# Overlap of the first token half's normalisation and transposes with the tail of the output projection, and an earlier split of the second FFN weight block

A Trainium2 kernel in raw Bass, reviewed for correctness before it was run.

## The reference

~~~python
import math
import jax, jax.numpy as jnp
from jax import lax
import numpy as np
D_MODEL = 2048
BATCH = 1
SEQ = 256
DEPTH = 1
MEM_LEN = 256
EPS = 1e-6
NSA_HEADS = 8
NSA_KV_GROUPS = 2
NSA_HPG = NSA_HEADS // NSA_KV_GROUPS
HEAD_DIM = 128
CMP_BLOCK = 32
CMP_STRIDE = 16
CMP_HIDDEN = 256
SEL_BLOCK = 64
SEL_TOPK = 16
SEL_LOCAL = 2
FORCE_SCORE = 1e4
WINDOW = 512
WIN_QBLOCK = 128
SEL_QCHUNK = 32
RET_HEADS = 4
RET_QK_DIM = 128
RET_V_DIM = 256
RET_CHUNK = 128
MEM_HEADS = 4
MEM_HEAD_DIM = 256
REL_BUCKETS = 32
REL_MAX_DIST = 128
D_FF = 5632
CONV_WIDTH = 3
NSA_Q = NSA_HEADS * HEAD_DIM
NSA_KV = 3 * 2 * NSA_KV_GROUPS * HEAD_DIM
NSA_GATES = 3 * NSA_HEADS
RET_QK = RET_HEADS * RET_QK_DIM
RET_V = RET_HEADS * RET_V_DIM
MEM_Q = MEM_HEADS * MEM_HEAD_DIM
N_BRANCH = 3
BRANCH_GATES = N_BRANCH * D_MODEL
SPLITS = (NSA_Q, NSA_KV, NSA_GATES, RET_QK, RET_QK, RET_V, RET_V, MEM_Q, BRANCH_GATES)
IN_COLS = NSA_Q + NSA_KV + NSA_GATES + 2 * RET_QK + 2 * RET_V + MEM_Q + BRANCH_GATES
kernel_name = 'hybrid_nsa_retention_memory_block'
def rmsnorm(x, g):
    xf = x.astype(jnp.float32)
    y = xf * lax.rsqrt(jnp.mean(xf * xf, axis=-1, keepdims=True) + EPS)
    return (y * g.astype(jnp.float32)).astype(x.dtype)
def t5_bucket(rel):
    n = jnp.maximum(rel, 0)
    max_exact = REL_BUCKETS // 2
    nf = jnp.maximum(n, 1).astype(jnp.float32)
    large = max_exact + (jnp.log(nf / max_exact) / math.log(REL_MAX_DIST / max_exact)
                         * (REL_BUCKETS - max_exact)).astype(jnp.int32)
    large = jnp.minimum(large, REL_BUCKETS - 1)
    return jnp.where(n < max_exact, n, large)
def masked_softmax(s, mask):
    s = jnp.where(mask, s.astype(jnp.float32), -1e30)
    m = jnp.max(s, axis=-1, keepdims=True)
    p = jnp.where(mask, jnp.exp(s - m), 0.0)
    return p / jnp.maximum(jnp.sum(p, axis=-1, keepdims=True), 1e-30)
def nsa_attention(q, kv, gates, tbl, pe_k, w1_k, w2_k, pe_v, w1_v, w2_v):
    B, G, Hg, S, dh = q.shape
    scale = dh ** -0.5
    t_pos = jnp.arange(S)
    k_c, v_c = kv[0, 0], kv[0, 1]
    k_s, v_s = kv[1, 0], kv[1, 1]
    k_w, v_w = kv[2, 0], kv[2, 1]
    n_cmp = (S - CMP_BLOCK) // CMP_STRIDE + 1
    starts = jnp.arange(n_cmp) * CMP_STRIDE
    tok = starts[:, None] + jnp.arange(CMP_BLOCK)[None, :]
    def compress(t, pe, w1, w2):
        blocks = t[:, :, tok] + pe
        flat = blocks.reshape(B, G, n_cmp, CMP_BLOCK * dh)
        return jax.nn.silu(flat @ w1) @ w2
    kc = compress(k_c, pe_k, w1_k, w2_k)
    vc = compress(v_c, pe_v, w1_v, w2_v)
    rel_c = t_pos[:, None] - (starts + CMP_BLOCK - 1)[None, :]
    s_cmp = jnp.einsum('bghsd,bgnd->bghsn', q, kc) * scale + tbl[:, :, t5_bucket(rel_c)]
    p_cmp = masked_softmax(s_cmp, rel_c >= 0)
    o_cmp = jnp.einsum('bghsn,bgnd->bghsd', p_cmp.astype(vc.dtype), vc)
    n_sel = S // SEL_BLOCK
    top_k = min(SEL_TOPK, n_sel)
    blk_start = jnp.arange(n_sel) * SEL_BLOCK
    overlap = ((starts[:, None] < blk_start[None, :] + SEL_BLOCK)
               & (starts[:, None] + CMP_BLOCK > blk_start[None, :])).astype(jnp.float32)
    imp = jnp.einsum('bghsn,nj->bgsj', p_cmp, overlap)
    cur = (t_pos // SEL_BLOCK)[:, None]
    jb = jnp.arange(n_sel)[None, :]
    forced = (jb == 0) | ((cur - jb >= 0) & (cur - jb < SEL_LOCAL))
    imp = jnp.where(forced, FORCE_SCORE, imp)
    imp = jnp.where(jb <= cur, imp, -1.0)
    _, sel_idx = lax.top_k(imp, top_k)
    n_ch = S // SEL_QCHUNK
    L = top_k * SEL_BLOCK
    q_ch = jnp.moveaxis(q.reshape(B, G, Hg, n_ch, SEL_QCHUNK, dh), 3, 0)
    idx_ch = jnp.moveaxis(sel_idx.reshape(B, G, n_ch, SEL_QCHUNK, top_k), 2, 0)
    offs = jnp.arange(SEL_BLOCK)
    g_i = jnp.arange(G)[None, :, None, None, None]
    h_i = jnp.arange(Hg)[None, None, :, None, None]
    gather = jax.vmap(jax.vmap(lambda src, ix: src[ix]))
    def sel_chunk(args):
        qc, ic, c0 = args
        t = c0 * SEL_QCHUNK + jnp.arange(SEL_QCHUNK)
        pos = (ic[..., None] * SEL_BLOCK + offs).reshape(B, G, SEL_QCHUNK, L)
        ks = gather(k_s, pos)
        vs = gather(v_s, pos)
        rel = t[None, None, :, None] - pos
        bias = tbl[g_i, h_i, t5_bucket(rel)[:, :, None]]
        s = jnp.einsum('bghcd,bgcld->bghcl', qc, ks) * scale + bias
        p = masked_softmax(s, (rel >= 0)[:, :, None])
        return jnp.einsum('bghcl,bgcld->bghcd', p.astype(vs.dtype), vs)
    o_sel = lax.map(sel_chunk, (q_ch, idx_ch, jnp.arange(n_ch)))
    o_sel = jnp.moveaxis(o_sel, 0, 3).reshape(B, G, Hg, S, dh)
    nqb = S // WIN_QBLOCK
    span = WINDOW + WIN_QBLOCK
    kpad = jnp.pad(k_w, ((0, 0), (0, 0), (WINDOW, 0), (0, 0)))
    vpad = jnp.pad(v_w, ((0, 0), (0, 0), (WINDOW, 0), (0, 0)))
    q_wb = jnp.moveaxis(q.reshape(B, G, Hg, nqb, WIN_QBLOCK, dh), 3, 0)
    a = jnp.arange(WIN_QBLOCK)[:, None]
    c = jnp.arange(span)[None, :]
    rel_w = WINDOW + a - c
    bias_w = tbl[:, :, t5_bucket(rel_w)]
    band = (rel_w >= 0) & (rel_w < WINDOW)
    def win_block(args):
        qb, i = args
        kb = lax.dynamic_slice_in_dim(kpad, i * WIN_QBLOCK, span, axis=2)
        vb = lax.dynamic_slice_in_dim(vpad, i * WIN_QBLOCK, span, axis=2)
        valid = band & (i * WIN_QBLOCK - WINDOW + c >= 0)
        s = jnp.einsum('bghqd,bgkd->bghqk', qb, kb) * scale + bias_w
        p = masked_softmax(s, valid)
        return jnp.einsum('bghqk,bgkd->bghqd', p.astype(vb.dtype), vb)
    o_win = lax.map(win_block, (q_wb, jnp.arange(nqb)))
    o_win = jnp.moveaxis(o_win, 0, 3).reshape(B, G, Hg, S, dh)
    o = gates[0] * o_cmp + gates[1] * o_sel + gates[2] * o_win
    return o.transpose(0, 3, 1, 2, 4).reshape(B, S, G * Hg * dh)
def rotate_half(x, cos, sin):
    x1, x2 = jnp.split(x, 2, axis=-1)
    return jnp.concatenate([x1 * cos - x2 * sin, x2 * cos + x1 * sin], axis=-1)
def retention(q, k, v):
    B, H, S, dk = q.shape
    dv = v.shape[-1]
    q = q.astype(jnp.float32)
    k = k.astype(jnp.float32)
    v = v.astype(jnp.float32)
    theta = 1.0 / (10000.0 ** jnp.linspace(0.0, 1.0, dk // 2, dtype=jnp.float32))
    ang = jnp.arange(S, dtype=jnp.float32)[:, None] * theta[None, :]
    cos, sin = jnp.cos(ang), jnp.sin(ang)
    q = rotate_half(q, cos, sin)
    k = rotate_half(k, cos, sin) * (dk ** -0.5)
    gamma = 1.0 - jnp.exp2(-5.0 - jnp.arange(H, dtype=jnp.float32))
    log_g = jnp.log(gamma)
    C = RET_CHUNK
    n = S // C
    j = jnp.arange(C, dtype=jnp.float32)
    diff = j[:, None] - j[None, :]
    dmat = jnp.where(diff >= 0, jnp.exp(jnp.maximum(diff, 0.0)[None] * log_g[:, None, None]), 0.0)
    xi = jnp.exp((j + 1.0)[None, :] * log_g[:, None])
    zeta = jnp.exp((C - 1.0 - j)[None, :] * log_g[:, None])
    g_chunk = jnp.exp(C * log_g)
    def to_chunks(t):
        return jnp.moveaxis(t.reshape(B, H, n, C, t.shape[-1]), 2, 0)
    def step(R, inp):
        qi, ki, vi = inp
        inner = jnp.einsum('bhid,bhmd->bhim', qi, ki) * dmat
        o = (jnp.einsum('bhim,bhme->bhie', inner, vi)
             + jnp.einsum('bhid,bhde->bhie', qi, R) * xi[:, :, None])
        R = R * g_chunk[:, None, None] + jnp.einsum('bhmd,bhme->bhde', ki * zeta[:, :, None], vi)
        return R, o
    R0 = jnp.zeros((B, H, dk, dv), jnp.float32)
    _, o = lax.scan(step, R0, (to_chunks(q), to_chunks(k), to_chunks(v)))
    o = jnp.moveaxis(o, 0, 2).reshape(B, H, S, dv)
    mu = jnp.mean(o, axis=-1, keepdims=True)
    var = jnp.mean(jnp.square(o - mu), axis=-1, keepdims=True)
    o = (o - mu) * lax.rsqrt(var + EPS)
    return o.transpose(0, 2, 1, 3).reshape(B, S, H * dv)
def memory_attention(mq, mk, mv):
    scale = mq.shape[-1] ** -0.5
    s = jnp.einsum('bshd,bmhd->bhsm', mq, mk).astype(jnp.float32) * scale
    p = jax.nn.softmax(s, axis=-1)
    o = jnp.einsum('bhsm,bmhd->bshd', p.astype(mv.dtype), mv)
    return o.reshape(mq.shape[0], mq.shape[1], -1)
def causal_dwconv(u, w, b):
    S = u.shape[1]
    up = jnp.pad(u, ((0, 0), (CONV_WIDTH - 1, 0), (0, 0)))
    y = b
    for kk in range(CONV_WIDTH):
        y = y + w[kk] * up[:, kk:kk + S]
    return y
def setup_inputs(seed: int = 0) -> dict:
    key = jax.random.key(seed)
    ks = jax.random.split(key, 26)
    f32 = jnp.float32
    def nrm(k, shape, scale):
        return jax.random.normal(k, shape, f32) * scale
    def gain(k):
        return 1.0 + 0.05 * jax.random.normal(k, (DEPTH, D_MODEL), f32)
    flat_cmp = CMP_BLOCK * HEAD_DIM
    return {
        'x': nrm(ks[0], (BATCH, SEQ, D_MODEL), 1.0),
        'mem': nrm(ks[1], (BATCH, MEM_LEN, D_MODEL), 1.0),
        'w_in': nrm(ks[2], (DEPTH, D_MODEL, IN_COLS), D_MODEL ** -0.5),
        'cmp_pe_k': nrm(ks[3], (DEPTH, CMP_BLOCK, HEAD_DIM), 0.5),
        'cmp_w1_k': nrm(ks[4], (DEPTH, flat_cmp, CMP_HIDDEN), flat_cmp ** -0.5),
        'cmp_w2_k': nrm(ks[5], (DEPTH, CMP_HIDDEN, HEAD_DIM), CMP_HIDDEN ** -0.5),
        'cmp_pe_v': nrm(ks[6], (DEPTH, CMP_BLOCK, HEAD_DIM), 0.5),
        'cmp_w1_v': nrm(ks[7], (DEPTH, flat_cmp, CMP_HIDDEN), flat_cmp ** -0.5),
        'cmp_w2_v': nrm(ks[8], (DEPTH, CMP_HIDDEN, HEAD_DIM), CMP_HIDDEN ** -0.5),
        'rel_bias': nrm(ks[9], (REL_BUCKETS, NSA_HEADS), 0.5),
        'w_mem_kv': nrm(ks[10], (DEPTH, D_MODEL, 2 * MEM_Q), D_MODEL ** -0.5),
        'w_br_nsa': nrm(ks[11], (DEPTH, NSA_Q, D_MODEL), NSA_Q ** -0.5),
        'w_br_ret': nrm(ks[12], (DEPTH, RET_V, D_MODEL), RET_V ** -0.5),
        'w_br_mem': nrm(ks[13], (DEPTH, MEM_Q, D_MODEL), MEM_Q ** -0.5),
        'w_o': nrm(ks[14], (DEPTH, D_MODEL, D_MODEL), D_MODEL ** -0.5),
        'w_up': nrm(ks[15], (DEPTH, D_MODEL, 2 * D_FF), D_MODEL ** -0.5),
        'conv_w': nrm(ks[16], (DEPTH, CONV_WIDTH, 2 * D_FF), CONV_WIDTH ** -0.5),
        'conv_b': nrm(ks[17], (DEPTH, 2 * D_FF), 0.01),
        'w_down': nrm(ks[18], (DEPTH, D_FF, D_MODEL), D_FF ** -0.5),
        'g_pre_mix': gain(ks[19]),
        'g_post_mix': gain(ks[20]),
        'g_mem': gain(ks[21]),
        'g_pre_ffn': gain(ks[22]),
        'g_post_ffn': gain(ks[23]),
    }
def reference(x, mem, w_in, cmp_pe_k, cmp_w1_k, cmp_w2_k, cmp_pe_v, cmp_w1_v, cmp_w2_v,
              rel_bias, w_mem_kv, w_br_nsa, w_br_ret, w_br_mem, w_o, w_up, conv_w, conv_b,
              w_down, g_pre_mix, g_post_mix, g_mem, g_pre_ffn, g_post_ffn):
    B, S, D = x.shape
    M = mem.shape[1]
    G, Hg, dh = NSA_KV_GROUPS, NSA_HPG, HEAD_DIM
    pts = np.cumsum(np.array(SPLITS))[:-1].tolist()
    tbl = rel_bias.T.reshape(G, Hg, REL_BUCKETS)
    for l in range(DEPTH):
        h = rmsnorm(x, g_pre_mix[l])
        proj = h @ w_in[l]
        nq, nkv, ngate, rq, rk, rv, rg, mq, bg = jnp.split(proj, pts, axis=-1)
        q_a = nq.reshape(B, S, G, Hg, dh).transpose(0, 2, 3, 1, 4)
        kv_a = nkv.reshape(B, S, 3, 2, G, dh).transpose(2, 3, 0, 4, 1, 5)
        gate_a = jax.nn.sigmoid(ngate.reshape(B, S, 3, G, Hg)).transpose(2, 0, 3, 4, 1)[..., None]
        y_a = nsa_attention(q_a, kv_a, gate_a.astype(x.dtype), tbl,
                            cmp_pe_k[l], cmp_w1_k[l], cmp_w2_k[l],
                            cmp_pe_v[l], cmp_w1_v[l], cmp_w2_v[l])
        q_r = rq.reshape(B, S, RET_HEADS, RET_QK_DIM).transpose(0, 2, 1, 3)
        k_r = rk.reshape(B, S, RET_HEADS, RET_QK_DIM).transpose(0, 2, 1, 3)
        v_r = rv.reshape(B, S, RET_HEADS, RET_V_DIM).transpose(0, 2, 1, 3)
        y_b = (retention(q_r, k_r, v_r).astype(x.dtype) * jax.nn.silu(rg))
        mem_n = rmsnorm(mem, g_mem[l])
        mkv = (mem_n @ w_mem_kv[l]).reshape(B, M, 2, MEM_HEADS, MEM_HEAD_DIM)
        y_c = memory_attention(mq.reshape(B, S, MEM_HEADS, MEM_HEAD_DIM),
                               mkv[:, :, 0], mkv[:, :, 1])
        bgate = jax.nn.sigmoid(bg.reshape(B, S, N_BRANCH, D))
        merged = (bgate[:, :, 0] * (y_a @ w_br_nsa[l])
                  + bgate[:, :, 1] * (y_b @ w_br_ret[l])
                  + bgate[:, :, 2] * (y_c @ w_br_mem[l]))
        x = x + rmsnorm(merged @ w_o[l], g_post_mix[l])
        h2 = rmsnorm(x, g_pre_ffn[l])
        u = causal_dwconv(h2 @ w_up[l], conv_w[l], conv_b[l])
        u_gate, u_val = jnp.split(u, 2, axis=-1)
        f = (jax.nn.gelu(u_gate, approximate=True) * u_val) @ w_down[l]
        x = x + rmsnorm(f, g_post_ffn[l])
    return x
_drawn_inputs = setup_inputs
def setup_inputs(seed=0):
    import zlib
    import numpy as np
    out = dict(_drawn_inputs(seed))
    spreads = {}
    factors = {'conv_b': 7.031,
     'g_mem': 5.878,
     'cmp_pe_k': 8.0,
     'cmp_w1_k': 5.173,
     'cmp_w2_k': 5.051,
     'rel_bias': 3.609}
    for name, (base, spread) in spreads.items():
        noise = np.random.default_rng([zlib.crc32(name.encode()), seed]).standard_normal(out[name].shape)
        drawn = base * np.exp(spread * noise) if base else spread * noise
        out[name] = __import__('jax').numpy.asarray(drawn.astype(out[name].dtype))
    for name, factor in factors.items():
        out[name] = (out[name] * factor).astype(out[name].dtype)
    return out
~~~

## The kernel before

This version passed the check below.

Parts that the change does not touch are left out, as marked.

~~~python
import math
from contextlib import ExitStack
import numpy as np
import concourse.bass as bass
from concourse import mybir
F32 = mybir.dt.float32
F32R = mybir.dt.float32r
ACT = mybir.ActivationFunctionType
ALU = mybir.AluOpType
AX = mybir.AxisListType
P = 128
S = 256
D = 2048
KT = D // P
TT = S // P
GW = 256
CK = 4
EPS = 1e-6
HEADS, GROUPS, DH = 8, 2, 128
HPG = HEADS // GROUPS
COPIES = 128 // HEADS
CB, CS = 32, 16
NC = (S - CB) // CS + 1
NC0 = (P - CB) // CS + 1
RH, RDK = 4, 128
MH, MD = 4, 256
FF = 5632
BUCKETS, MAXD = 32, 128
MASKED = -1e30
REL = 384
STEPS = FF // 512
C_NQ = 0
C_KV = 1024
C_NG = C_KV + 1536
C_RQ = C_NG + 24
C_RK = C_RQ + 512
C_RV = C_RK + 512
C_RG = C_RV + 1024
C_MQ = C_RG + 1024
C_BG = C_MQ + 1024
PHASES = [("mq", 4, 4), ("mk", 4, 4), ("mv", 4, 2), ("nq", 4, 4), ("kv0", 3, 3), ("mix", 7, 3),
# ... lines 42 to 49 left out
MIX = [("cmp", 0), ("kv", 0), ("cmp", 1), ("kv", 1), ("cmp", 2), ("cmp", 3), ("kv", 2)]
A_X, A_M = 0, 4096
A_MQ, A_MK, A_MV = 0, 2048, 4096
A_NQ = 6144
A_KC, A_VC, A_KS, A_VS, A_KW, A_VW = (8192 + 512 * n for n in range(6))
A_RQ, A_RK, A_RSW, A_RV, A_RG = 0, 1024, 2048, 4096, 6144
A_MERGED, A_GATE, A_SQ = 0, 8192, 8192
NSA_P = [(768, NC0), (0, P), (P, P), (768 + NC0, NC), (2 * P, S), (2 * P + S, S)]
W_P, W_PT, W_CT, W_QS = 0, 792, 1560, 1816
W_MP, W_MPT, W_MS, W_MVS = 0, 512, 1024, 1536
W_QR, W_RT, W_IN, W_YB = 0, 512, 1024, 1408
W_RGT = 2048
W_RB, W_ROW = 1408, 1536
W_RD, W_ONE, W_RX, W_RM = 512, 896, 2304, 2048
W_SIG, W_HID, W_HT = 0, 0, 1024
W_Y, W_PROD, W_TMP = 0, 1024, 0
# ... lines 66 to 68 left out
A_U, A_UB = 8192, 9216
UP_PAIRS = ((0, 1), (6, 7))
OUT_PARTS = [(0, 0, 1024), (0, 1024, 1024), (1, 0, 512), (1, 512, 512), (1, 1024, 512), (1, 1536, 512)]
NSA_LINKS = 11
PAIRS = ((0, 1), (2, 7))
DOWN_PAIRS = ((2, 3), (4, 5))
LAST_BANKS = ((0, 1, 6, 7), (2, 3, 4, 5))
NSA_BEFORE, NSA_AFTER = (0, 1, 2), (3,)
# ... lines 77 to 93 left out
def build(nc, x, w_in, cmp_w1_k, cmp_w2_k, cmp_w1_v, cmp_w2_v, rel_bias,
# ... lines 95 to 97 left out
    with ctx:
        def sb(name, shape, dt=F32):
            return ctx.enter_context(nc.sbuf_tensor(name, shape, dt))
        def sem(name):
            return ctx.enter_context(nc.semaphore(name))
# ... lines 103 to 125 left out
        ps = [ctx.enter_context(nc.psum_tensor(f"bank{i}", [P, 512], F32)) for i in range(8)]
# ... lines 127 to 137 left out
        s_half, s_neg, s_pad, s_one = sem("half_const"), sem("masked_row"), sem("pads_zero"), sem("ones")
        s_ssq, s_sq, s_var, s_rstd = sem("squares"), sem("group_squares"), sem("mean_square"), sem("rstd")
        s_fs, s_fold, s_col = sem("feature_squares"), sem("squares_folded"), sem("token_sums")
        s_rd, s_rt = sem("token_rstd_diagonal"), sem("rstd_rows")
# ... lines 142 to 148 left out
        m_qst, m_vst, m_s, m_nm, m_ex, m_p, m_t, m_te, m_o, m_h, m_l = (sem("mem_" + n) for n in (
            "queries_staged", "values_staged", "scores", "max", "exp", "probs", "transposed", "pt", "out", "hi", "lo"))
        a_st, a_s, a_nm, a_ex, a_p, a_t, a_ta, a_tv, a_o, a_h, a_l = (sem("nsa_" + n) for n in (
            "staged", "scores", "max", "exp", "probs", "transposed", "pt_win", "pt_sel", "out", "hi", "lo"))
        r_c, r_q, r_i, r_d, r_o, r_v, r_rs, r_y, r_t, r_h, r_l = (sem("ret_" + n) for n in (
            "products", "qk", "inner", "decayed", "out", "var", "rstd", "y", "transposed", "hi", "lo"))
        s_swap, s_rgt, s_rgv, s_stats = sem("halves_swapped"), sem("ret_gate_tanh"), sem("ret_gate_made"), sem("stats_made")
        s_mg, s_mt, s_mgh, s_mgl = sem("merged"), sem("merged_transposed"), sem("merged_hi"), sem("merged_lo")
# ... lines 157 to 165 left out
        X = arena[:, A_X:A_X + 4096].rearrange("p (t n) -> p t n", t=TT)
        M = arena[:, A_M:A_M + 4096].rearrange("p (t n) -> p t n", t=TT)
        GP = tables[:, :]
# ... lines 169 to 184 left out
        CMP_LAST = Q0["mix"] + 5
        WO_LAST, UP_FIRST, DN_LAST = Q0["wo"] + 7, Q0["up0"], Q0["dn"] + 1
# ... lines 187 to 411 left out
        def _(act):
            def hi(q, c):
                if isinstance(q, int) and q == CMP_LAST:
                    act.wait_ge(s_early, 64)
                    act.wait_ge(pe_done, 4 * q + (c - 3))
                    nc.scalar.activation(whi[:, c].rearrange("p k n -> p (k n)"), early(c), ACT.Copy).then_inc(hi_done, 1)
                    return
                act.wait_ge(loaded[c], 16 * q + 16)
                if isinstance(q, int) and q == WO_LAST:
                    act.wait_ge(pe_done, 4 * Q0["wo"])
                    nc.scalar.activation(held(0, c), wraw[:, c].rearrange("p k n -> p (k n)"), ACT.Copy).then_inc(hi_done, 1)
                    return
                if isinstance(q, int) and q == DN_LAST:
                    nc.scalar.activation(kept(0, c), wraw[:, c].rearrange("p k n -> p (k n)"), ACT.Copy).then_inc(hi_done, 1)
                    return
                if isinstance(q, int) and q == UP_FIRST:
                    act.wait_ge(pe_done, 4 * (q - 1) + (c - 3))
                elif not (isinstance(q, int) and q == 0):
                    act.wait_ge(pe_done, 4 * q + (c - 3))
                nc.scalar.activation(whi[:, c], wraw[:, c], ACT.Copy).then_inc(hi_done, 1)
            def ahead(q, chunks=range(4)):
                for c in chunks:
                    hi(q + 1, c)
            def plain(q0, trips):
                with act.Fori(0, trips) as i:
# ... lines 437 to 450 left out
            for c in range(4):
                tiles_hi(h_hi, 0, c)
                hi(0, c)
            for c in range(4):
                square(0, c)
                hi(1, c)
            act.wait_ge(s_wg, 16)
            act.wait_ge(s_pad, 3)
# ... lines 459 to 522 left out
                    e = nc.scalar.activation(token_rows(A_GATE, t, i), ps[PAIRS[i % 2][t]][:, :], ACT.Tanh, scale=half_rstd_col(t))
                e.then_inc(evac[i % 2], 1)
            def merged_hi(g):
                for b in range(2):
                    act.wait_ge(s_mt, 2 * g + b + 1)
                    nc.scalar.activation(m_hi[:, 4 * g + 2 * b:4 * g + 2 * b + 2, :].rearrange("p k s -> p (k s)"), ps[4 + b][:, :],
                                         ACT.Copy, scale=0.5).then_inc(s_mgh, 1)
            for n in range(3):
                for b in range(2):
                    act.wait_ge(evac[b], G0[f"bg{n}"] // 2)
                for i in range(4):
                    q = Q0[f"bg{n}"] + 2 * i
                    for j in range(2):
                        ahead(q + j, (0, 1, 2))
                        if j:
                            gate_tanh(n, i)
                        ahead(q + j, (3,))
                        if n == 0 and i < 2:
                            r = 2 * i + j
                            act.wait_ge(r_t, r + 1)
                            nc.scalar.activation(r_hi[:, 512 * r:512 * (r + 1)], ps[6][:, :], ACT.Copy).then_inc(r_h, 1)
                if n < 2:
                    plain(Q0[f"br{n}"], 2)
            for i in range(4):
                ahead(Q0["br2"] + i, (0, 1, 2))
                if i:
                    merged_hi(i - 1)
                ahead(Q0["br2"] + i, (3,))
            def group_squares(i, t):
                nc.scalar.activation(work[:, 512 * t:512 * (t + 1)], ps[PAIRS[i % 2][t]][:, :], ACT.Square,
                                     accum_out=sq[:, 0, t, i:i + 1]).then_inc(s_sq, 1)
            act.wait_ge(s_var, 1)
            for i in range(4):
                q = Q0["wo"] + 2 * i
                ahead(q, (0, 1, 2))
                if i == 0:
                    merged_hi(3)
                ahead(q, (3,))
                ahead(q + 1, (0, 1, 2) if i < 3 else (0, 1))
                if i < 3:
                    act.wait_ge(pe_done, 4 * (q + 1) + 4)
                    for t in range(TT):
                        group_squares(i, t)
                    ahead(q + 1, (3,))
            def row_squares(t, h):
                act.wait_ge(s_x2, 3 * t + h + 1)
                own = slice(*X2_PARTS[h])
                nc.scalar.activation((r_hi, r_lo)[t][:, own], X[:, t, own], ACT.Square, accum_out=sq[:, 1, t, h:h + 1]).then_inc(s_ssq, 1)
            def half_hi(t, pairs):
                for p in pairs:
                    act.wait_ge(s_tr, 8 * t + p + 1)
                    for k in (2 * p, 2 * p + 1):
                        e = nc.scalar.activation(h_hi[:, k, t * P:(t + 1) * P], half_tile(t, k), ACT.Copy,
                                                 scale=gain[:, 2 * KT + k:2 * KT + k + 1])
                    e.then_inc(s_trh, 1)
            act.wait_ge(s_woh, 1)
            group_squares(3, 0)
            ahead(WO_LAST, (2, 3))
            half_hi(0, range(4))
            act.wait_ge(pe_done, 4 * WO_LAST + 4)
            group_squares(3, 1)
            half_hi(0, range(4, 8))
            for h in range(3):
                row_squares(0, h)
            half_hi(1, range(8))
            for h in range(3):
                row_squares(1, h)
            def up_quads(q, s):
                for n in range(4):
                    a, j = n // 2, n % 2
                    ahead(q + n, (0, 1, 2))
                    act.wait_ge(pe_done, 4 * (q + n) + 4)
                    if not (isinstance(s, int) and a == 0):
                        act.wait_ge(s_u, 4 * s + n - 1)
                    if isinstance(s, int) and n == 0:
                        for t in range(TT):
                            act.wait_ge(s_rstd, 5 + t)
                            e = nc.scalar.activation(arena[:, A_UB + S * t:A_UB + S * (t + 1)], ps[UP_PAIRS[0][0]][:, S * t:S * (t + 1)],
                                                     ACT.Copy, scale=st[:, 10 + t:11 + t])
                    else:
                        for t in range(TT):
                            e = nc.scalar.activation(up_tile(A_UB, j, t), ps[UP_PAIRS[j][t]][:, S:2 * S], ACT.Copy)
                    e.then_inc(s_ub, 1)
                    ahead(q + n, (3,))
                    act.wait_ge(s_u, 4 * s + n + 1)
                    if not (isinstance(s, int) and a == 0):
                        act.wait_ge(s_prod, 2 * s + a)
                    for t in range(TT):
                        col = 4 * s + (44 * j + 2 * a + t)
                        e = nc.scalar.activation(work[:, W_Y + 512 * j + S * t:W_Y + 512 * j + S * (t + 1)], up_tile(A_U, j, t),
                                                 ACT.Identity, bias=conv[:, 3, bass.ds(col, 1)], scale=conv[:, 2, bass.ds(col, 1)])
                    e.then_inc(s_y, 1)
                    if j:
                        act.wait_ge(s_tap, 4 * s + 2 * a + 1)
                        nc.scalar.activation(work[:, W_Y:W_Y + 512], work[:, W_Y:W_Y + 512], ACT.Gelu_apprx_tanh).then_inc(s_gelu, 1)
            def split_hi(s, u):
                act.wait_ge(s_prod, 2 * s + 2)
                nc.scalar.activation(r_hi[:, 1024 * u:1024 * (u + 1)], work[:, W_PROD:W_PROD + 1024], ACT.Copy).then_inc(s_ah, 1)
            act.wait_ge(s_conv, 16)
            up_quads(Q0["up0"], 0)
            split_hi(0, 0)
            with act.Fori(0, (STEPS - 1) // 2) as i:
                for u in range(2):
                    q = 12 * i + (Q0["ffn"] + 6 * u)
                    up_quads(q, 2 * i + (u + 1))
                    ahead(q + 4)
                    split_hi(2 * i + (u + 1), 1 - u)
                    ahead(q + 5)
            ahead(Q0["dn"])
            for t in range(TT):
                for g in range(4):
                    act.wait_ge(s_dn, 4 + 8 * (STEPS - 1) + 4 * t + g + 1)
                    nc.scalar.activation(h_hi[:, 2 * (2 * g + t):2 * (2 * g + t + 1), :].rearrange("p k s -> p (k s)"),
                                         M[:, t, 512 * g:512 * (g + 1)], ACT.Square, accum_out=sq[:, 0, t, g:g + 1]).then_inc(s_sq, 1)
        @block.vector
        def _(dve):
            V = nc.vector
            ch = Chain(dve, dch)
            for free in (m_l, a_l, r_l):
                dve.sem_inc(free, 1)
            dve.sem_inc(s_dn, 4)
            def lo(q, c):
                dve.wait_ge(hi_done, 4 * q + (c + 1))
                if isinstance(q, int) and q == CMP_LAST:
                    V.tensor_tensor(wlo[:, c].rearrange("p k n -> p (k n)"), early(c), whi[:, c].rearrange("p k n -> p (k n)").bitcast(F32),
                                    ALU.subtract).then_inc(lo_done, 1)
                elif isinstance(q, int) and q == DN_LAST:
                    V.tensor_tensor(kept(1, c), wraw[:, c].rearrange("p k n -> p (k n)"), kept(0, c).bitcast(F32),
                                    ALU.subtract).then_inc(lo_done, 1)
                elif isinstance(q, int) and q == WO_LAST:
                    V.tensor_tensor(held(1, c), wraw[:, c].rearrange("p k n -> p (k n)"), held(0, c).bitcast(F32),
                                    ALU.subtract).then_inc(lo_done, 1)
                else:
                    V.tensor_tensor(wlo[:, c], wraw[:, c], whi[:, c].bitcast(F32), ALU.subtract).then_inc(lo_done, 1)
            def ahead(q, chunks=range(4)):
                for c in chunks:
                    lo(q + 1, c)
            def by_column(q, b, dst, n=0, scale=1.0, chunks=(0, 1, 2), source=None, late=(3,)):
                ahead(q, chunks)
# ... lines 662 to 699 left out
            for c in range(4):
                tiles_lo(h_hi, h_lo, 0, c)
                lo(0, c)
            lo(1, 0)
            for c in range(1, 4):
                fold(0, c)
                lo(1, c)
            fold_rest()
            dve.wait_ge(s_wgh, 1)
# ... lines 709 to 913 left out
                    for t in range(TT):
                        dst = work[:, W_TMP + 512 * t:W_TMP + 512 * (t + 1)] if n else token_rows(A_MERGED, t, i)
                        ch.add(V.scalar_tensor_tensor(dst, token_rows(A_GATE, t, i), 1.0, ps[PAIRS[i % 2][t]][:, :], ALU.add, ALU.mult))
                    ch.wait()
                    dve.sem_inc(evac[i % 2], 1)
                    if n:
                        for t in range(TT):
                            e = V.tensor_tensor(token_rows(A_MERGED, t, i), token_rows(A_MERGED, t, i),
                                                work[:, W_TMP + 512 * t:W_TMP + 512 * (t + 1)], ALU.add)
                            if n == 2:
                                e.then_inc(s_mg, 1)
                            else:
                                ch.add(e)
                    ahead(q, (3,))
            dve.wait_ge(s_gpost, 16)
            def with_gain(i, t):
                ch.add(V.tensor_tensor(M[:, t, 512 * i:512 * (i + 1)], ps[PAIRS[i % 2][t]][:, :], GP[:, 512 * i:512 * (i + 1)], ALU.mult))
            for i in range(4):
                q = Q0["wo"] + 2 * i
                ahead(q, (0, 1))
                if i == 0:
                    merged_lo(3)
                ahead(q, (2, 3))
                ahead(q + 1, (0, 1, 2) if i < 3 else (0, 1))
                if i < 3:
                    for t in range(TT):
                        dve.wait_ge(s_sq, 2 * i + t + 1)
                        with_gain(i, t)
                    ch.wait()
                    dve.sem_inc(evac[i % 2], 1)
                    ahead(q + 1, (3,))
            def post(dst, t, at, width, done):
                own = slice(at, at + width)
                V.scalar_tensor_tensor(dst[:, t, own], M[:, t, own], st[:, 4 + t:5 + t], X[:, t, own], ALU.mult, ALU.add).then_inc(done, 1)
            def half_square(t, at, parts, n):
                ch.link(V.tensor_reduce(st[:, at + t:at + t + 1], sq[:, n, t, 0:parts], AX.X, ALU.add))
                V.tensor_scalar(st[:, at + 2 + t:at + 3 + t], st[:, at + t:at + t + 1], 1.0 / D, EPS, ALU.mult, ALU.add).then_inc(s_var, 1)
            def residual(t, h):
                a, b = X2_PARTS[h]
                dve.wait_ge(s_x[2 * (a // 1024) + t], 16)
                post(X, t, a, b - a, s_x2)
            def diagonal(t):
                V.tensor_scalar(work[:, W_DIAG + P * t:W_DIAG + P * (t + 1)], eye[:, :], st[:, 10 + t:11 + t], None, ALU.mult).then_inc(s_dg, 1)
            def half_lo(t, pairs):
                for p in pairs:
                    dve.wait_ge(s_trh, KT + 8 * t + p + 1)
                    for k in (2 * p, 2 * p + 1):
                        e = V.scalar_tensor_tensor(h_lo[:, k, t * P:(t + 1) * P], half_tile(t, k), gain[:, 2 * KT + k:2 * KT + k + 1],
                                                   h_hi[:, k, t * P:(t + 1) * P].bitcast(F32), ALU.mult, ALU.subtract)
                    e.then_inc(s_trl, 1)
            dve.wait_ge(s_conv, 16)
            dve.wait_ge(s_sq, 7)
            half_square(0, 0, 4, 0)
            with_gain(3, 0)
            ch.wait()
            dve.wait_ge(s_rstd, 3)
            for h in range(3):
                residual(0, h)
            ahead(WO_LAST, (2, 3))
            half_lo(0, range(3))
            dve.wait_ge(s_sq, 8)
            half_square(1, 0, 4, 0)
            with_gain(3, 1)
            ch.wait()
            dve.sem_inc(evac[1], 1)
            half_lo(0, (3,))
            dve.wait_ge(s_rstd, 4)
            residual(1, 0)
            half_lo(0, (4, 5))
            residual(1, 1)
            residual(1, 2)
            half_lo(0, (6, 7))
            dve.wait_ge(evac[0], G0["up0"] // 2)
            dve.wait_ge(evac[1], G0["up0"] // 2)
            dve.sem_inc(s_gsc, 1)
            half_lo(1, range(8))
            for t in range(TT):
                dve.wait_ge(s_ssq, 3 * t + 3)
                half_square(t, 6, 3, 1)
            for t in range(TT):
                dve.wait_ge(s_rstd, 5 + t)
                diagonal(t)
            def up_quads(q, s):
                for n in range(4):
                    a, j = n // 2, n % 2
                    ahead(q + n, (0, 1, 2))
                    if isinstance(s, int) and n == 0:
                        dve.wait_ge(s_ut, 1)
                        e = V.tensor_copy(arena[:, A_U:A_U + 512], ps[UP_PAIRS[0][1]][:, :])
                    else:
                        if isinstance(s, int) and n == 1:
                            dve.wait_ge(s_r2, 1)
                            ch.add(V.tensor_copy(arena[:, A_R2:A_R2 + S], ps[2][:, 0:S]))
                            ch.wait()
                            dve.sem_inc(s_r2c, 1)
                        dve.wait_ge(s_ub, 4 * s + (n + 1))
                        for t in range(TT):
                            e = V.tensor_tensor(up_tile(A_U, j, t), ps[UP_PAIRS[j][t]][:, 0:S], up_tile(A_UB, j, t), ALU.add)
                        ch.link(e)
                        e = V.tensor_tensor(both_tiles(A_U, j), both_tiles(A_U, j),
                                            arena[:, A_R2:A_R2 + S].unsqueeze(1).to_broadcast([P, 2, S]), ALU.mult)
                    e.then_inc(s_u, 1)
                    ahead(q + n, (3,))
                    dve.wait_ge(s_u, 4 * s + (n + 1))
                    dve.sem_inc(evac[j], 1)
                    dve.wait_ge(s_y, 4 * s + (n + 1))
                    for tap in (1, 0):
                        for t in range(2):
                            d = 2 - tap
                            y = work[:, W_Y + 512 * j + S * t + d:W_Y + 512 * j + S * (t + 1)]
                            e = V.scalar_tensor_tensor(y, up_tile(A_U, j, t)[:, 0:S - d], conv[:, tap, bass.ds(4 * s + (44 * j + 2 * a + t), 1)], y,
                                                       ALU.mult, ALU.add)
                            if tap:
                                ch.add(e)
                        if tap:
                            ch.wait()
                    e.then_inc(s_tap, 1)
                    if j:
                        dve.wait_ge(s_gelu, 2 * s + (a + 1))
                        dve.wait_ge(s_tap, 4 * s + (2 * a + 2))
                        if not isinstance(s, int):
                            dve.wait_ge(s_ah, s)
                        V.tensor_tensor(work[:, W_PROD + 512 * a:W_PROD + 512 * (a + 1)], work[:, W_Y:W_Y + 512],
                                        work[:, W_Y + 512:W_Y + 1024], ALU.mult).then_inc(s_prod, 1)
            def split_lo(s, u):
                dve.wait_ge(s_ah, s + 1)
                V.tensor_tensor(r_lo[:, 1024 * u:1024 * (u + 1)], work[:, W_PROD:W_PROD + 1024],
                                r_hi[:, 1024 * u:1024 * (u + 1)].bitcast(F32), ALU.subtract).then_inc(s_al, 1)
            def down_group(q, g, t):
                dve.wait_ge(pe_done, 4 * q + (2 * g + 2))
                f = M[:, t, 512 * g:512 * (g + 1)]
                return V.tensor_tensor(f, ps[DOWN_PAIRS[g % 2][t]][:, :], f, ALU.add)
            up_quads(Q0["up0"], 0)
            split_lo(0, 0)
            dve.wait_ge(s_f0, 1)
            with dve.Fori(0, (STEPS - 1) // 2) as i:
                ch.enter(i, 24)
                for u in range(2):
                    q = 12 * i + (Q0["ffn"] + 6 * u)
                    up_quads(q, 2 * i + (u + 1))
                    for g in range(4):
                        ahead(q + 4 + g // 2, (2 * (g % 2), 2 * (g % 2) + 1))
                        for t in range(TT):
                            down_group(q + 4, g, t).then_inc(s_dn, 1)
# ... lines 1058 to 1066 left out
            for t in range(TT):
# ... lines 1068 to 1073 left out
                dve.wait_ge(s_sq, 8 + 4 * t + 4)
                half_square(t, 0, 4, 0)
                times_gain(3, t)
                ch.wait()
# ... lines 1078 to 1082 left out
        def _(pe):
            T = nc.tensor
# ... lines 1085 to 1128 left out
            def chunk_w_half(q, c, t, pair, hi_, lo_, k0, last):
# ... lines 1130 to 1132 left out
                for k in range(2):
                    xh, xl = hi_(k0 + k)[:, t * P:(t + 1) * P], lo_(k0 + k)[:, t * P:(t + 1) * P]
                    if q == WO_LAST:
                        vh, vl = held(0, c)[:, 512 * k:512 * (k + 1)], held(1, c)[:, 512 * k:512 * (k + 1)]
                    else:
# ... lines 1138 to 1143 left out
                elif last:
                    e.then_inc(s_woh, 1)
            def chunk_n_half(q, c, t):
                if t == 0:
                    pe.wait_ge(lo_done, 4 * q + (c + 1))
# ... lines 1149 to 1155 left out
                if t:
                    e.then_inc(pe_done, 1)
            def normed_transposes(t, pairs):
                for p in pairs:
                    if p == 0:
# ... lines 1161 to 1186 left out
            H, MM = (tiles(h_hi), tiles(h_lo)), (tiles(m_hi), tiles(m_lo))
            YM = MM
            YA = (tiles(m_hi, 8), tiles(m_lo, 8))
            YR = (flat(r_hi), flat(r_lo))
            def bank_free(b, before):
                if not (isinstance(before, int) and before == 0):
                    pe.wait_ge(evac[b], before)
            def quad(chunk, q, b, before, x_, between={}, tiles_ready=None):
# ... lines 1195 to 1197 left out
                for c in range(4):
                    if tiles_ready is not None:
                        pe.wait_ge(tiles_ready[0], tiles_ready[1] + 2 * c + 2)
                    chunk(q, c, b, *x_, 4 * c, c == 0, c == 3)
                    if c in between:
                        between[c]()
            def group(q, chunks, i, phase, x_, between={}, tiles_ready=None):
# ... lines 1205 to 1212 left out
                for c in range(chunks):
                    if tiles_ready is not None:
                        pe.wait_ge(tiles_ready[0], tiles_ready[1] + c + 1)
                    chunk_w(q + c // 4, c % 4, pair, *x_, 2 * c, c == 0, c == chunks - 1)
# ... lines 1217 to 1364 left out
            def inner(r):
                pe.wait_ge(r_q, r + 1)
                k = W_QR + S
                T.matmul(ps[3][:, 0:S], work[:, k:k + P], work[:, W_QR:W_QR + S], start=True, stop=True)
                T.matmul(ps[3][:, S:S + P], work[:, k + P:k + S], work[:, W_QR + P:W_QR + S], start=True, stop=True).then_inc(r_i, 1)
            def retained(r):
                pe.wait_ge(r_d, r + 1)
                v = [arena[:, 512 * r + A_RV + S * u:512 * r + A_RV + S * (u + 1)] for u in range(TT)]
                T.matmul(bank(4, 0), work[:, W_IN:W_IN + P], v[0], start=True, stop=True)
                T.matmul(bank(4, 1), work[:, W_IN + P:W_IN + 2 * P], v[0], start=True, stop=False)
                T.matmul(bank(4, 1), work[:, W_IN + 2 * P:W_IN + 3 * P], v[1], start=False, stop=True).then_inc(r_o, 1)
            def y_transposes(r):
                pe.wait_ge(r_y, r + 1)
                pe.wait_ge(r_l, r + 1)
                for u in range(2):
                    for t in range(TT):
                        e = T.transpose(bank(6, u)[:, t * P:(t + 1) * P], work[:, W_YB + S * t + P * u:W_YB + S * t + P * (u + 1)], eye[:, :])
                e.then_inc(r_t, 1)
            def next_row(r):
                if r:
                    y_transposes(r - 1)
                if r < RH:
                    inner(r)
            def merged_transposes(g):
                pe.wait_ge(s_mg, 2 * g + 2)
                if g:
                    pe.wait_ge(s_mgl, 2 * g)
                for b in range(2):
                    for u in range(2):
                        for t in range(TT):
                            at = A_MERGED + D * t + P * (4 * g + 2 * b + u)
                            e = T.transpose(bank(4 + b, u)[:, t * P:(t + 1) * P], arena[:, at:at + P], eye[:, :])
                    e.then_inc(s_mt, 1)
            for n, y in enumerate((YM, YA, YR)):
                for i in range(4):
                    steps = {}
                    if n == 0:
                        for j in range(2):
                            r = 2 * i + j
                            if r <= RH:
                                steps[4 * j] = lambda r=r: next_row(r)
                            if r < RH:
                                steps[4 * j + 1] = lambda r=r: retained(r)
                    group(Q0[f"bg{n}"] + 2 * i, 8, i, f"bg{n}", H, steps)
                if n == 2:
                    pe.wait_ge(r_l, RH + 1)
                for i in range(4):
                    group(Q0[f"br{n}"] + i, 4, i, f"br{n}", y, {2: lambda: merged_transposes(i - 1)} if n == 2 and i else {})
            for i in range(3):
                group(Q0["wo"] + 2 * i, 8, i, "wo", MM, {2: lambda: merged_transposes(3)} if i == 0 else {}, (s_mgl, 0) if i == 0 else None)
            pe.wait_ge(evac[1], G0["wo"] // 2 + 1)
            for c in range(2):
                chunk_w(WO_LAST - 1, c, PAIRS[1], *MM, 2 * c, c == 0, False)
            for t in range(TT):
                for c in range(2, 4):
                    chunk_w_half(WO_LAST - 1, c, t, PAIRS[1], *MM, 2 * c, False)
                for c in range(4):
                    chunk_w_half(WO_LAST, c, t, PAIRS[1], *MM, 8 + 2 * c, c == 3)
            def up_quads(q, s):
                for n in range(4):
                    if s == 0 and n == 0:
                        bank_free(0, up_group(0))
                        for t in range(TT):
                            normed_transposes(t, range(4))
                            chunk_n_half(q, 0, t)
                            normed_transposes(t, (4, 5))
                            chunk_n_half(q, 1, t)
                            normed_transposes(t, (6, 7))
                            chunk_n_half(q, 2, t)
                            chunk_n_half(q, 3, t)
                        continue
                    quad(chunk_u, q + n, n % 2, up_group(s) + n // 2, H, {1: up_rows_transposes, 3: second_rstd_to_rows} if s == 0 and n == 1 else {})
            def down(q, s, u):
                pe.wait_ge(s_al, s + 1)
                for n in range(4):
                    pe.wait_ge(s_dn, 8 * s + (2 * n + 2))
                    for k in range(2):
                        chunk_w(q + n // 2, 2 * (n % 2) + k, DOWN_PAIRS[n % 2], *YR, 4 * u + 2 * k, k == 0, k == 1)
            def last_down(q, s, u):
                pe.wait_ge(s_al, s + 1)
                for b in range(2):
                    pe.wait_ge(evac[b], up_group(s + 1))
                for t in range(TT):
                    if t:
                        pe.wait_ge(s_dn, 8 * s + 4)
                    for g in range(4):
                        o = ps[LAST_BANKS[t][g]][:, :]
                        for c in range(2):
                            n = 4 * (g // 2) + 2 * (g % 2) + c
                            if t == 0:
                                pe.wait_ge(lo_done, 4 * q + n + 1)
                            if g < 2:
                                vh, vl = wide(whi, n), wide(wlo, n)
                            else:
                                vh, vl = (kept(b, n - 4).rearrange("p (k n) -> p k n", k=2) for b in range(2))
                            for k in range(2):
                                j = 4 * u + 2 * c + k
                                xh, xl = (v(j)[:, t * P:(t + 1) * P] for v in YR)
                                T.matmul(o, xh, vh[:, k, :], start=c == 0 and k == 0, stop=False)
                                T.matmul(o, xh, vl[:, k, :], start=False, stop=False)
                                e = T.matmul(o, xl, vh[:, k, :], start=False, stop=c == 1 and k == 1)
                        e.then_inc(s_dl, 1)
            up_quads(Q0["up0"], 0)
            pe.wait_ge(s_r2c, 1)
            for s in range(STEPS - 1):
                q = Q0["ffn"] + 6 * s
                up_quads(q, s + 1)
                down(q + 4, s, s % 2)
            last_down(Q0["dn"], STEPS - 1, 0)
def constants():
    eye = np.eye(P, dtype=np.float32)
    onehot = np.zeros((BUCKETS + 1, REL), np.float32)
    for c in range(REL):
        rel = S - 1 - c
        if rel < 0:
            onehot[BUCKETS, c] = 1.0
            continue
        b = rel
        if rel >= BUCKETS // 2:
            b = BUCKETS // 2 + int(math.log(rel / (BUCKETS // 2)) / math.log(MAXD / (BUCKETS // 2)) * (BUCKETS - BUCKETS // 2))
        onehot[min(b, BUCKETS - 1), c] = 1.0
    theta = (np.float32(1.0) / np.power(np.float32(10000.0), np.linspace(0.0, 1.0, RDK // 2, dtype=np.float32))).astype(np.float32)
    ang = (theta[:, None] * np.arange(S, dtype=np.float32)[None, :]).astype(np.float32).astype(np.float64)
    cos = np.tile(np.cos(ang), (2, 1))
    sin = np.concatenate([-np.sin(ang), np.sin(ang)], 0)
    scale = RDK ** -0.5
    parts = [cos, cos * scale, sin, sin * scale]
    diff = np.arange(S)[None, :] - np.arange(P)[:, None]
# ... lines 1493 to 1500 left out
_INS = ["x", "w_in", "cmp_w1_k", "cmp_w2_k", "cmp_w1_v", "cmp_w2_v", "rel_bias",
# ... lines 1502 to 1516 left out
def kernel(**inputs):
# ... lines 1518 to 1523 left out
    args = [nc.dram_tensor(n, a.shape, mybir.dt.from_np(a.dtype), kind="ExternalInput").ap() for n, a in arrays.items()]
    scratch = nc.dram_tensor("bias_rows", (P, HEADS, REL), F32).ap()
    out = nc.dram_tensor("out_y", (1, S, D), F32, kind="ExternalOutput").ap()
# ... lines 1527 to 1530 left out
~~~

## The change

The change shortens the hand-over from the output projection to the first FFN up-projection. The transposes of token half 0 are issued between and after the last projection chunks of token half 1, and the transposes of pairs 0 to 3 of half 1 are issued before the last up-projection chunk of half 0. ScalarE and VectorE reorder their high/low splits, residuals and statistics to match. They also split the first three chunks of weight block `UP_FIRST + 1` around the row-square work instead of at the start of `up_quads`.

~~~diff
--- before.py
+++ after.py
@@ -577,21 +577,25 @@
                     e.then_inc(s_trh, 1)
             act.wait_ge(s_woh, 1)
             group_squares(3, 0)
             ahead(WO_LAST, (2, 3))
-            half_hi(0, range(4))
+            half_hi(0, range(6))
             act.wait_ge(pe_done, 4 * WO_LAST + 4)
             group_squares(3, 1)
-            half_hi(0, range(4, 8))
+            half_hi(0, (6, 7))
+            half_hi(1, range(8))
+            hi(UP_FIRST + 1, 0)
             for h in range(3):
                 row_squares(0, h)
-            half_hi(1, range(8))
+            hi(UP_FIRST + 1, 1)
+            hi(UP_FIRST + 1, 2)
             for h in range(3):
                 row_squares(1, h)
             def up_quads(q, s):
                 for n in range(4):
                     a, j = n // 2, n % 2
-                    ahead(q + n, (0, 1, 2))
+                    if not (isinstance(s, int) and n == 0):
+                        ahead(q + n, (0, 1, 2))
                     act.wait_ge(pe_done, 4 * (q + n) + 4)
                     if not (isinstance(s, int) and a == 0):
                         act.wait_ge(s_u, 4 * s + n - 1)
                     if isinstance(s, int) and n == 0:
@@ -968,36 +972,42 @@
             ch.wait()
             dve.wait_ge(s_rstd, 3)
             for h in range(3):
                 residual(0, h)
-            ahead(WO_LAST, (2, 3))
-            half_lo(0, range(3))
+            ahead(WO_LAST, (2,))
+            half_lo(0, range(4))
+            ahead(WO_LAST, (3,))
             dve.wait_ge(s_sq, 8)
             half_square(1, 0, 4, 0)
+            half_lo(0, (4,))
             with_gain(3, 1)
             ch.wait()
             dve.sem_inc(evac[1], 1)
-            half_lo(0, (3,))
             dve.wait_ge(s_rstd, 4)
             residual(1, 0)
-            half_lo(0, (4, 5))
+            half_lo(0, (5,))
             residual(1, 1)
+            half_lo(0, (6, 7))
             residual(1, 2)
-            half_lo(0, (6, 7))
             dve.wait_ge(evac[0], G0["up0"] // 2)
             dve.wait_ge(evac[1], G0["up0"] // 2)
             dve.sem_inc(s_gsc, 1)
             half_lo(1, range(8))
-            for t in range(TT):
-                dve.wait_ge(s_ssq, 3 * t + 3)
-                half_square(t, 6, 3, 1)
+            lo(UP_FIRST + 1, 0)
+            dve.wait_ge(s_ssq, 3)
+            half_square(0, 6, 3, 1)
+            lo(UP_FIRST + 1, 1)
+            lo(UP_FIRST + 1, 2)
+            dve.wait_ge(s_ssq, 6)
+            half_square(1, 6, 3, 1)
             for t in range(TT):
                 dve.wait_ge(s_rstd, 5 + t)
                 diagonal(t)
             def up_quads(q, s):
                 for n in range(4):
                     a, j = n // 2, n % 2
-                    ahead(q + n, (0, 1, 2))
+                    if not (isinstance(s, int) and n == 0):
+                        ahead(q + n, (0, 1, 2))
                     if isinstance(s, int) and n == 0:
                         dve.wait_ge(s_ut, 1)
                         e = V.tensor_copy(arena[:, A_U:A_U + 512], ps[UP_PAIRS[0][1]][:, :])
                     else:
@@ -1419,20 +1429,24 @@
                 for c in range(2, 4):
                     chunk_w_half(WO_LAST - 1, c, t, PAIRS[1], *MM, 2 * c, False)
                 for c in range(4):
                     chunk_w_half(WO_LAST, c, t, PAIRS[1], *MM, 8 + 2 * c, c == 3)
+                    if t:
+                        normed_transposes(0, {0: range(4), 2: (4, 5), 3: (6, 7)}.get(c, ()))
             def up_quads(q, s):
                 for n in range(4):
                     if s == 0 and n == 0:
                         bank_free(0, up_group(0))
-                        for t in range(TT):
-                            normed_transposes(t, range(4))
-                            chunk_n_half(q, 0, t)
-                            normed_transposes(t, (4, 5))
-                            chunk_n_half(q, 1, t)
-                            normed_transposes(t, (6, 7))
-                            chunk_n_half(q, 2, t)
-                            chunk_n_half(q, 3, t)
+                        for c in range(4):
+                            if c == 3:
+                                normed_transposes(1, range(4))
+                            chunk_n_half(q, c, 0)
+                        chunk_n_half(q, 0, 1)
+                        normed_transposes(1, (4, 5))
+                        chunk_n_half(q, 1, 1)
+                        normed_transposes(1, (6, 7))
+                        chunk_n_half(q, 2, 1)
+                        chunk_n_half(q, 3, 1)
                         continue
                     quad(chunk_u, q + n, n % 2, up_group(s) + n // 2, H, {1: up_rows_transposes, 3: second_rstd_to_rows} if s == 0 and n == 1 else {})
             def down(q, s, u):
                 pe.wait_ge(s_al, s + 1)
~~~

## The check

The check is the build for the chip, then a run in the instruction-level simulator with its race detector on. The run must end, and the outputs must be finite and agree with the reference within bounds. The ways it can end:

A. it passes
B. a data race: two accesses to the same memory (SBUF, PSUM or DRAM) that nothing orders, a PSUM bank conflict among them
C. a semaphore race: a wait that different increments can meet, or an increment or clear that is not ordered with a wait and can change what the wait sees
D. deadlock or hang: instructions wait on each other for ever, whether the build finds the cycle, the simulator stops, or the run times out
E. NaN or inf turns up in an output or on the way
F. wrong values: finite, but they differ from the reference by more than the check allows
G. a read of memory that was never written or still holds another tile's data, or an access out of bounds
H. the build refuses the kernel: no space, an operand or instruction that the hardware rules do not allow, or a check of the builder such as low-precision accumulation
I. the chip stops the program with an error

## The review, before the run

**Weight split counters.** ScalarE now calls `hi(UP_FIRST + 1, 0)`, then 1, then 2. The first `up_quads` skips those three through `if not (isinstance(s, int) and n == 0)` and still issues chunk 3. VectorE mirrors this, so `hi_done` and `lo_done` rise in the same chunk order and each chunk is split once. Inside `Fori`, `s` is not an int, so the steady state is unchanged. `hi(UP_FIRST + 1, c)` waits for `pe_done` at 4·UP_FIRST + c + 1. That is the increment of `chunk_n_half(q, c, 1)`, after both halves have read `whi` and `wlo`. Safe.

**Cycle hunt, half 0.**
- PE finishes chunks 2 and 3 of `WO_LAST - 1` for t=1 before any transpose. So `hi(UP_FIRST, 2)` and `hi(UP_FIRST, 3)` can run.
- The transposes of pairs 0–3 need `residual(0, h)`. That depends on `s_woh`, `s_sq` 7 and `s_rstd` 3, and on nothing from t=1.
- Pairs 4 and 5 come after c=2 and should need `half_lo` of pairs 0 and 1. `half_lo(0, range(4))` supplies it before VectorE waits for `s_sq` 8.
- ScalarE's `half_hi(0, range(6))` needs `s_tr` 6, which PE gives before c=3. `pe_done` 4·WO_LAST+4 then follows. No cycle.
- Pairs 6 and 7 come after c=3 and need `half_lo` pairs 2 and 3, already done.

**Cycle hunt, half 1.**
- PE runs chunks 0–2 of t=0, which need `half_lo` up to pair 5, then transposes pairs 0–3 of t=1.
- VectorE gives `residual(1, 0)`, pair 5, `residual(1, 1)`, pairs 6 and 7, `residual(1, 2)`.
- ScalarE runs `half_hi(1)`, hi 0, row squares 0, hi 1, hi 2, row squares 1. VectorE runs lo 0, `s_ssq` 3, lo 1, lo 2, `s_ssq` 6. These agree.
- A cycle remains possible only if hidden load code puts the next block behind the row-square statistics. Nothing shown does.

**PSUM.** The t=1 accumulation stays open in bank 7 while transposes write elsewhere. The old ScalarE order ran `half_hi(0, range(4))` before `group_squares(3, 1)`, so pairs 0–3 cannot use bank 7. The Trainium skill's PSUM page ties clears and collisions to a bank and quadrant, so other banks do not disturb this sum. Recycling a bank for pair p+4 needs a wait on `s_trl`. The body of `normed_transposes` is not shown. If it relied on the waits inside `chunk_n_half`, the new order would race. The new VectorE order suggests an explicit wait per pair.

**SBUF.** `row_squares` writes `r_hi` and `r_lo` after `pe_done` 4·WO_LAST+4, and `split_hi` and `split_lo` come later. X is written once per part before its readers. `group_squares` scratch in `work` is unchanged.

**Least trust.** `normed_transposes(0, {0: range(4), ...})` lets `half_hi` and `half_lo` write `h_hi` and `h_lo` for pairs 0–3 while PE still reads `held(0, c)` and `held(1, c)` for c=1..3. `held` needs 2·4·1024 = 8192 columns, and `h_hi` plus `h_lo` offer exactly 2·16·256 = 8192. Were `held` there, pairs 2 and 3 would overwrite chunk 1 before its t=1 matmuls, a race. The guard `act.wait_ge(pe_done, 4 * Q0["wo"])` points instead to storage last read by `br2`, such as `r_hi` and `r_lo`. `h_hi` is last read in `bg2`. The definition is not visible, so this suspicion is only partly closed.

**Numerics.** Operands and accumulation order within each bank are the same, and `sq`, `st` and `s_var` keep their order. No new uninitialised read was found.

Chances: A 58%, B 27%, C 2%, D 7%, E 1%, F 3%, G 1%, H 1%, I 0%.

Forecast: A.

## The result

The version failed with a data race.

~~~text
RaceCondition: Single-core race (core 0)
WRITE(hx) without proper synchronization with prior op READ(hx) which is PE instruction #5442, but this WRITE is only synchronized with PE instructions through #5437.
Prior Instruction I-11471 :  PE Matmult out=[dt.float32@bank7_set:[[512, 128], [1, 512]]] in=[dt.float32r@hx_set+1024:[[8192, 128], [1, 512]], dt.float32r@m_lo_set+2688:[[4096, 128], [1, 128]]] start_tensor_calc=False stop_tensor_calc=False tile_size=(128, 128) tile_position=(0, 0) 
Current Instruction I-2819 : ACT Activation wait:S[transposed]>=3 out=[dt.float32r@hx_set+1024:[[8192, 128], [1, 128]]] in=[dt.float32@bank5_set:[[512, 128], [1, 128]], 0, dt.float32@gain_set+36:[[48, 128], [1, 1]], 0] func=ActivationFunctionType.Copy 
~~~

## The repair

A later version passed the same check. Against the failing version:

~~~diff
--- before.py
+++ after.py
@@ -1425,19 +1425,19 @@
             pe.wait_ge(evac[1], G0["wo"] // 2 + 1)
             for c in range(2):
                 chunk_w(WO_LAST - 1, c, PAIRS[1], *MM, 2 * c, c == 0, False)
             for t in range(TT):
                 for c in range(2, 4):
                     chunk_w_half(WO_LAST - 1, c, t, PAIRS[1], *MM, 2 * c, False)
                 for c in range(4):
                     chunk_w_half(WO_LAST, c, t, PAIRS[1], *MM, 8 + 2 * c, c == 3)
                     if t:
-                        normed_transposes(0, {0: range(4), 2: (4, 5), 3: (6, 7)}.get(c, ()))
+                        normed_transposes(0, (2 * c, 2 * c + 1))
             def up_quads(q, s):
                 for n in range(4):
                     if s == 0 and n == 0:
                         bank_free(0, up_group(0))
                         for c in range(4):
                             if c == 3:
                                 normed_transposes(1, range(4))
                             chunk_n_half(q, c, 0)
                         chunk_n_half(q, 0, 1)
~~~

## Why

**The fault.** On PE, this line places the half-0 transposes inside the last four weight chunks of token half 1:

`normed_transposes(0, {0: range(4), 2: (4, 5), 3: (6, 7)}.get(c, ()))`

After chunk c=0 it issues pairs 0 to 3. Chunk c=1 follows in program order, and it still reads its weight from `held(0, 1)` and `held(1, 1)`.

**What the message names.**
- The write is an ACT Copy that waits for `S[transposed]>=3`, with its scale at `gain_set+36`. In `half_hi` the wait is `8 * t + p + 1` and the scale column is `2 * KT + k`. So t=0, p=2, k=4. Its output `hx_set+1024` is `h_hi[:, 4, 0:P]`, since 4·256 = 1024.
- The read is a matmul into bank 7 with `m_lo_set+2688`. `PAIRS[1]` is (2, 7), so bank 7 is t=1. 2688 = 10·256 + 128 is tile 10 of token half 1. In `chunk_w_half(WO_LAST, c, t, PAIRS[1], *MM, 8 + 2 * c, c == 3)` tile 10 is c=1, k=0. Its 512-column weight starts at `hx_set+1024`.

So `held(0, 1)` lies in `hx`, on the storage of `h_hi`. A held chunk is 1024 columns and a tile of `h_hi` is 256. If the chunks follow one another, chunk c covers tiles 4c to 4c+3, which are pairs 2c and 2c+1.

**The order of events.** PE runs chunk 0 of t=1, then the transposes of pairs 0 to 3, then chunk 1. `s_tr` reaches 3 at pair 2, before chunk 1 starts. Before it writes pairs 2 and 3, ACT has nothing later from PE to wait for: `act.wait_ge(pe_done, 4 * WO_LAST + 4)` stands after `half_hi(0, range(6))`. ACT may therefore write tiles 4 and 5, and then 6 and 7, over a weight not yet read.

The tool's numbers fit this. If #5437 is the last transpose of pair 2, then pair 3 is #5438 and #5439. The first three matmuls of chunk 1 are then #5440 to #5442.

Before the change, all of these transposes came after all of `WO_LAST`. `s_tr` then also implied that the held weights had been read.

**The rest of the schedule.** Pairs 0 and 1 overlay chunk 0, pairs 4 and 5 follow c=2, and pairs 6 and 7 follow c=3. By this mapping only pairs 2 and 3 came too early.

**The repair.** `normed_transposes(0, (2 * c, 2 * c + 1))` issues each two pairs after the chunk whose storage they overwrite. `s_tr` at 3 and 4 now follows chunk 1. That gives a real order, so it cures the fault and does not merely silence the check. Nothing else differs between the failing and the passing version. The new ACT and DVE order, the reordered half-1 transposes and the earlier split of `UP_FIRST + 1` all remain in the version that passed.

**Not settled.** The report names one conflict. `half_lo` for pairs 2 and 3 waits only on `s_trh`, which ACT raises. It would race in the same way with `held(1, 1)` if that lies on `h_lo`. No message shows it, but the repair would order it too.

## On a chip

Harm is possible on a chip: the Trainium skill's big-picture architecture page says that engines run in parallel and are ordered only through semaphores, so ACT could replace part of a weight chunk with gain-scaled activations before PE reads it. That would spoil output-projection columns 1536 to 1663 and 1792 to 1919 for tokens 128 to 255, and nothing in the printed code would report it. Whether the timing would let ACT win is not shown by any run.

## The review in hindsight

The review named the cause but chose another letter. Under "Least trust" it counted 8192 columns for `held`, saw that `h_hi` plus `h_lo` offer exactly 8192, and said that pairs 2 and 3 would overwrite chunk 1 before its t=1 matmuls. It put B at 27% and A at 58%.

The step that went wrong is: "The guard `act.wait_ge(pe_done, 4 * Q0["wo"])` points instead to storage last read by `br2`, such as `r_hi` and `r_lo`." A wait that covers everything before `wo` covers the last `bg2` read of `h_hi` as well. It rules out neither home.

The size of the alternative was never checked against the count just made. Every printed use of `r_hi` and `r_lo` stays within 2048 columns, as in `r_hi[:, 1024 * u:1024 * (u + 1)]` for u of 0 and 1. Together that is 4096, half of what `held` needs. `m_hi` and `m_lo` are operands of the same matmuls. That left `h_hi` and `h_lo` as a pair that the printed code showed to fit.

The definition of `held` is left out above, so certainty was not available. The review admitted that its suspicion was "only partly closed", and the arithmetic favoured B.

The run stopped at the race, so it does not test the review's check for waiting cycles. The repaired version, which keeps the new ACT and DVE order, ran to the end.

## What to carry to other kernels

When a change moves a producer earlier in one engine's program, list what its semaphore used to imply besides its own result. Here `s_tr` also meant that all the held weights had been read. For storage with two uses, map each new write to the byte range of the old operand, and check that the signal it waits for comes after that operand's last read. If the alias is not visible, test every candidate home by size, and do not let a guard that fits several homes decide.
